# A change to a kernel

A Trainium2 kernel in raw Bass. Each change is traced through the code before it is run; then its result is given, and at the end why.

## The inputs

From the reference program:

~~~python
D_MODEL = 1024
BATCH = 1
SEQ = 256
DEPTH = 2
DEC_BATCH = 8
DEC_SEQ = 4
PAST_LEN = 2048
PAGE_SIZE = 128
D_MIX = D_MODEL
D_A = D_MIX // 4
D_B = D_MIX // 4
D_C = D_MIX // 4
D_D = D_MIX - D_A - D_B - D_C
CONV_A_W = 31
CONV_C_W = 3
CHUNK = 128
N_HEADS_B = 4
HD_B = D_B // N_HEADS_B
POOL_WINDOWS = (2, 4, 8, 16)
N_POOL_GROUPS = 4
POOL_GC = D_D // N_POOL_GROUPS
POOL_PAST = 15
D_IN = 2 * D_A + 2 * D_B + 3 * D_C + D_D
SPLIT_POINTS = (D_A, 2 * D_A, 2 * D_A + D_B, 2 * D_A + 2 * D_B, 2 * D_A + 2 * D_B + D_C,
                2 * D_A + 2 * D_B + 2 * D_C, 2 * D_A + 2 * D_B + 3 * D_C)
D_FF = (7 * D_MODEL) // 2
N_EXPERTS = 8
TOP_K = 2
MOE_BLOCK = 128
N_DENSE = (DEPTH + 1) // 2
N_MOE = DEPTH // 2
ALPHA = (2.0 * DEPTH) ** 0.25
BETA = (8.0 * DEPTH) ** -0.25
LN_EPS = 1e-5
kernel_name = "hymba_conv_gmlp_pool_deepnorm_decode"
~~~

The reference program's inputs, by name, type and shape:

~~~text
x_prompt: float32 [1, 256, 1024]
x_sample: float32 [8, 4, 1024]
state_conv_a: float32 [2, 8, 30, 256]
state_conv_c: float32 [2, 8, 2, 256]
state_pool_d: float32 [2, 8, 15, 256]
ln_in_g: float32 [1024]
ln_in_b: float32 [1024]
w_in: float32 [2, 1024, 2048]
conv_a_w: float32 [2, 31, 256]
conv_a_b: float32 [2, 256]
ln_a_g: float32 [2, 256]
ln_a_b: float32 [2, 256]
ln_v_g: float32 [2, 256]
ln_v_b: float32 [2, 256]
w_s: float32 [2, 4, 128, 128]
b_s: float32 [2, 4, 128]
conv_c_w: float32 [2, 3, 256]
w_pool: float32 [2, 4, 64, 64]
pool_scale: float32 [2, 256]
w_out: float32 [2, 1024, 1024]
ln_mix_g: float32 [2, 1024]
ln_mix_b: float32 [2, 1024]
w_ff_gate: float32 [1, 1024, 3584]
w_ff_up: float32 [1, 1024, 3584]
w_ff_down: float32 [1, 3584, 1024]
w_router: float32 [1, 1024, 8]
w_e_gate: float32 [1, 8, 1024, 3584]
w_e_up: float32 [1, 8, 1024, 3584]
w_e_down: float32 [1, 8, 3584, 1024]
ln_ffn_g: float32 [2, 1024]
ln_ffn_b: float32 [2, 1024]
~~~

## The kernel

This version passes the check below. Parts that the changes do not touch are left out, as marked.

~~~python
from contextlib import ExitStack
import numpy as np
import concourse.bass as bass
from concourse import mybir
ALU = mybir.AluOpType
ACT = mybir.ActivationFunctionType
AX_X = mybir.AxisListType.X
F32 = mybir.dt.float32
F32R = mybir.dt.float32r
I32 = mybir.dt.int32
U32 = mybir.dt.uint32
P = 128
DEPTH, D_MODEL, SEQ, DEC_BATCH, DEC_SEQ = 2, 1024, 256, 8, 4
N_SAMPLE = DEC_BATCH * DEC_SEQ
TOKENS = SEQ + N_SAMPLE
KB = D_MODEL // P
MB = 2
# ... lines 18 to 22 left out
D_FF, N_EXPERTS = 3584, 8
# ... lines 24 to 26 left out
TT = 3
TC = TOKENS + 2
XW = 304
TILE_ROWS = [P, P, TOKENS - 2 * P]
# ... lines 31 to 41 left out
W = 128
# ... lines 43 to 71 left out
    at = 2 * KB + layer * VEC_LAYER
# ... lines 73 to 78 left out
    at = 0
# ... lines 80 to 84 left out
def build(nc, t_in, t_out):
    ctx = ExitStack()
    with ctx:
        def sb(name, shape, dt=F32):
            return ctx.enter_context(nc.sbuf_tensor(name, shape, dt))
        def sem(name):
            return ctx.enter_context(nc.semaphore(name))
# ... lines 92 to 94 left out
        x_hi = sb("x_hi", [P, KB, XW], F32R)
        x_lo = sb("x_lo", [P, KB, XW], F32R)
        ad_hi = sb("ad_hi", [P, 2 * TOKENS], F32R)
        ad_lo = sb("ad_lo", [P, 2 * TOKENS], F32R)
        h_at = (nc.sbuf_base + 31) // 32 * 32
        h = sb("h", [P, KB, TOKENS])
        assert h_at + 2 * 4 * KB * W <= nc.sbuf_base
        r = sb("r", [P, KB, TOKENS])
        ybuf = sb("ybuf", [P, KB * TOKENS])
        ext_at = (nc.sbuf_base + 31) // 32 * 32
# ... lines 105 to 107 left out
        assert ext_at + 2 * 4 * KB * W <= nc.sbuf_base
        work_at = (nc.sbuf_base + 31) // 32 * 32
        work = sb("work", [P, FB * TOKENS])
        assert nc.sbuf_base == work_at + 4 * FB * TOKENS
# ... lines 112 to 114 left out
        odd_at = nc.sbuf_base + (P - nc.sbuf_base) % 512
        ws_t = sb("ws_t", [P, DEPTH, HEADS, CHUNK])
        ws_s = sb("ws_s", [N_SAMPLE, DEPTH, HEADS, N_SAMPLE])
        assert odd_at + 2 * 4 * GB * W <= nc.sbuf_base
        num_at = (nc.sbuf_base + 4 * TT * W + 31) // 32 * 32
        bs = sb("bs", [P, DEPTH, MB, TOKENS])
# ... lines 121 to 128 stand in the diff
        w_router = sb("w_router", [P, KB, N_EXPERTS])
        rstd_at = (nc.sbuf_base + 31) // 32 * 32
        rstd_bc = sb("rstd_bc", [P, TC])
        assert nc.sbuf_base == rstd_at + 4 * TC
        scat = nc.alloc_sbuf_tensor_at("scat0", [P, TOKENS], F32R, offset=rstd_at)
        var_tok = sb("var_tok", [P, TT])
        rstd_tok = sb("rstd_tok", [P, TT])
# ... lines 136 to 138 left out
        x_rows = nc.alloc_sbuf_tensor_at("x_rows", [P, 2, D_MODEL], F32, offset=h_at)
        r_tok = nc.alloc_sbuf_tensor_at("r_tok", [P, TT, D_MODEL], F32, offset=h_at + 2 * 4 * D_MODEL)
        token_rows = nc.dram_tensor("token_rows", [TT * P + TABLED * W, D_MODEL], F32, kind="Internal").ap()
        bank = [ctx.enter_context(nc.psum_tensor(f"bank{i}", [P, 512], F32)) for i in range(8)]
        def part(buf, at, *dims):
            n = int(np.prod(dims))
            v = buf[:, at:at + n]
            if len(dims) == 2:
                v = v.rearrange("p (a b) -> p a b", a=dims[0])
            if len(dims) == 3:
                v = v.rearrange("p (a b c) -> p a b c", a=dims[0], b=dims[1])
            return v, at + n
        at = 0
        acc_a_w, at = part(work, at, MB, TC)
        sig_w, at = part(work, at, MB, TC)
        gv_w, at = part(work, at, MB, TC)
        gu_w, at = part(work, at, MB, TC)
        cc_w, at = part(work, at, MB, TC)
        acc_a, sig, gv, gu, cc = (v[:, :, 0:TOKENS] for v in (acc_a_w, sig_w, gv_w, gu_w, cc_w))
        vn, at = part(work, at, MB, TOKENS)
        sq_s, at = part(work, at, MB, TOKENS)
        acc_c, at = part(work, at, MB, LEN_C)
        sum_a, at = part(work, at, MB, LEN_D)
        sum_b, at = part(work, at, MB, LEN_D)
        v_tok, at = part(work, at, TT, MB * P)
        acc_p, at = part(work, at, MB, SEQ)
        last_prod, at = part(work, at, SEQ)
# ... lines 166 to 183 left out
        r_sum_ffn, _ = part(ybuf, sum_at, TOKENS)
# ... lines 185 to 187 left out
        at = 0
        gate_e, at = part(work, at, 2, GC)
        sel_w, _ = part(bs[:, :, :, :].rearrange("p l b t -> p (l b t)"), 0, TT, W)
        def over_work(name, shape):
            nonlocal at
            t = nc.alloc_sbuf_tensor_at(name, shape, F32R, offset=work_at + 4 * at)
            at += int(np.prod(shape[1:]))
            assert at <= FB * TOKENS
# ... lines 196 to 199 left out
        at = 0
# ... lines 201 to 203 left out
        xs_hi, xs_lo = slots_of(x_hi), slots_of(x_lo)
        y_hi = [nc.alloc_sbuf_tensor_at(f"y_hi{e}", [P, KB, W], F32R, offset=o) for e, o in enumerate((ext_at, h_at))]
        y_lo = [nc.alloc_sbuf_tensor_at(f"y_lo{e}", [P, KB, W], F32R, offset=o + 4 * KB * W)
                for e, o in enumerate((ext_at, h_at))]
        y_rows = [nc.alloc_sbuf_tensor_at(f"y_rows{e}", [P, D_MODEL], F32, offset=ext_at + 4 * D_MODEL * e) for e in range(2)]
        mix_rows = [[x_rows[:, 0, :], x_rows[:, 1, :]], [y_rows[0][:, :], y_rows[1][:, :]], [x_rows[:, 0, :], x_rows[:, 1, :]]]
        tok_rows = [x_rows[:, 0, :], x_rows[:, 1, :], r_tok[:, 2, :]]
        scat = [scat, nc.alloc_sbuf_tensor_at("scat1", [P, TOKENS], F32R, offset=-(-pool_at // 128) * 128)]
        odd_hi = nc.alloc_sbuf_tensor_at("odd_hi", [P, GB * W], F32R, offset=odd_at)
        odd_lo = nc.alloc_sbuf_tensor_at("odd_lo", [P, GB * W], F32R, offset=odd_at + 4 * GB * W)
# ... lines 214 to 229 stand in the diff
        row_stats, at = part(ybuf, at, TT, 12)
        row_mean_var, at = part(ybuf, at, TT, 2)
        less_mean_rstd, at = part(ybuf, at, TT)
        logit_bias, at = part(ybuf, at, TT, N_EXPERTS)
        top_value, at = part(ybuf, at, TT, 8)
        top_index, at = part(ybuf, at, TT, 8)
        top_index = top_index.bitcast(U32)
        top_no, at = part(ybuf, at, TT, 2)
        chosen_wide, at = part(ybuf, at, 4 * N_EXPERTS)
        chosen = chosen_wide[:, 0:TT * N_EXPERTS].rearrange("p (t e) -> p t e", t=TT)
        cand_pos, at = part(ybuf, at, TT, CAND)
        cand_gate, at = part(ybuf, at, TT, CAND)
        col, at = part(ybuf, at, 8, TT)
        row_sum, at = part(ybuf, at, 2 * TT)
        less_mean, at = part(ybuf, at, TT)
        sq_sum, at = part(ybuf, at, TT)
        halves, at = part(ybuf, at, TT, 2)
        carrier, at = part(ybuf, at, 3 * TT)
        counts, at = part(ybuf, at, N_EXPERTS)
        is_extra, at = part(ybuf, at, CAND)
        extra_rank, at = part(ybuf, at, CAND)
        picked, at = part(ybuf, at, MAX_EXTRA, CAND)
        tmp, at = part(ybuf, at, max(MAX_EXTRA, CAND) * CAND)
        tab_f, at = part(ybuf, at, 1 + MAX_EXTRA)
        assert at <= KB * TOKENS
# ... lines 255 to 258 left out
        ident = const("ident")
        before = const("before")
# ... lines 261 to 283 left out
        proj_ready, r_ready, r_summed = sem("proj_ready"), sem("r_ready"), sem("r_summed")
        gate_ready, up_ready, silu_done, act_done = (sem("gate_ready"), sem("up_ready"),
                                                     sem("silu_done"), sem("act_done"))
        down_chunk = sem("down_chunk")
        st_a, st_c, st_d, st_v, st_y = sem("st_a"), sem("st_c"), sem("st_d"), sem("st_v"), sem("st_y")
        router_set, bias_logits = sem("router_set"), sem("bias_logits")
        logits_ready, logits_out, logits_turned = sem("logits_ready"), sem("logits_out"), sem("logits_turned")
        r_turned, tok_stats, mix_var, mix_rstd = sem("r_turned"), sem("tok_stats"), sem("mix_var"), sem("mix_rstd")
        mean_rstd_ready, tok_full, x_full = sem("mean_rstd_ready"), sem("tok_full"), sem("x_full")
        gb_in, rows_scaled, top_diff = sem("gb_in"), sem("rows_scaled"), sem("top_diff")
# ... lines 294 to 300 stand in the diff
        y_rows_free = sem("y_rows_free")
        mix_rows_in = [sem(f"mix_rows_in{t}") for t in range(TT)]
        rows_mixed, y_turned, y_even, y_odd = sem("rows_mixed"), sem("y_turned"), sem("y_even"), sem("y_odd")
        less_mean_done, tok_sq, tok_var = sem("less_mean_done"), sem("tok_sq"), sem("tok_var")
        tok_rstd, tok_normed = sem("tok_rstd"), sem("tok_normed")
        slot_row_ready, x_rows_in = sem("slot_row_ready"), sem("x_rows_in")
        route, tanh_done, chosen_ready, pos_ready = (sem("route"), sem("tanh_done"),
# ... lines 308 to 373 left out
        SCATTER_BANKS = [6, 7, 1, 2, 3, 0]
# ... lines 375 to 381 left out
        D_ORDER = [0, 6, 7, 4, 5, 2, 3, 1]
# ... lines 383 to 388 left out
        def _(sp):
# ... lines 390 to 436 left out
        def _(pe):
            mm = nc.tensor.matmul
# ... lines 439 to 480 left out
            def pair_sums(name, x, sq, pair, pair_sq, use):
                n = LNS.index(name)
                pe.wait_ge(pair, use)
                mm(bank[MEAN_BANK[name]][:, 0:TOKENS], ones[:, :], x, start=True, stop=True).then_inc(ln_mean, 1)
# ... lines 485 to 503 left out
            def first_k(name, outs):
                pe.wait_ge(in_hi_done, in_cuts(name) + 1)
                for out, c, at in outs:
                    for n, w in enumerate((w_hi, w_lo)):
                        mm(out, w[cut_no(c) % SPLIT][:, at:at + P], x_hi[:, 0, 0:TC], start=(n == 0), stop=False,
                           skip_group_check=True)
                pe.wait_ge(in_lo_done, in_cuts(name) + 1)
                for out, c, at in outs:
                    mm(out, w_hi[cut_no(c) % SPLIT][:, at:at + P], x_lo[:, 0, 0:TC], start=False, stop=False,
                       skip_group_check=True)
            def z_first_chunk(c0, i, norm=None):
# ... lines 515 to 519 left out
                for turn, (w, x) in enumerate(order):
# ... lines 521 to 528 left out
                    for k in range(KB):
# ... lines 530 to 535 left out
                        for n in range(FPC * i, FPC * (i + 1)):
                            at = k * FPC * P + Z_BLOCKS[n] % FPC * P
                            last = mm(bank[n][:, 0:TC], w_slots[w][:, at:at + P], x_parts[x][:, k, 0:TC],
                                      start=(turn == 0 and k == 0), stop=(turn == 2 and k == KB - 1),
                                      skip_group_check=True)
# ... lines 541 to 583 left out
            def mixer(layer, c0, norm):
# ... lines 585 to 630 left out
                def project(d, j):
                    c = c1 + j
                    for kk in range(FPC):
                        k = Y_ORDER[j * FPC + kk]
                        at = kk * D_MODEL + d * P
                        last = mm(bank[(6 + d) % 8][:, 0:TOKENS], ring[c % SLOTS][:, at:at + P], y[:, k, :],
                                  start=(j == 0 and kk == 0), stop=(j == KB // FPC - 1 and kk == FPC - 1),
                                  skip_group_check=True)
# ... lines 639 to 652 left out
                if layer:
                    pe.wait_ge(router_set, 4)
# ... lines 655 to 662 left out
                for j in range(3):
                    project(D_ORDER[7], j).then_inc(w_out_done, 1)
# ... lines 665 to 670 left out
                norm = ln_sums(f"mix{layer}", r, sq_l, lambda b: pe.wait_ge(r_ready, 2 * KB * layer + KB))
# ... lines 672 to 727 left out
            norm = ln_sums("ffn0", r, sq_l, lambda b: pe.wait_ge(r_ready, KB + b + 1))
            next(norm)
            c, norm = mixer(1, c, norm)
            def turn_rows(half):
                pe.wait_ge(r_ready, 2 * KB + (5 if half else KB))
                for t in range(TT):
                    rows = TILE_ROWS[t]
                    for j in range(4):
                        last = nc.tensor.transpose(bank[TURN_BANKS[half][t]][0:rows, j * P:(j + 1) * P],
                                                   r[:, 4 * half + j, t * P:t * P + rows], ident)
# ... lines 738 to 760 stand in the diff
            mm(bank[7][:, 0:32], before[:, :], chosen_wide[:, 0:32], start=True, stop=False, skip_group_check=True)
            for t in range(1, TT + 1):
                last = mm(bank[7][:, 8 * t:32], ones[:, :], chosen_wide[:, 0:32 - 8 * t], start=False, stop=(t == TT),
                          skip_group_check=True)
            last.then_inc(pos_ready, 1)
            keep_warm(1, 4)
            def first_bank(k):
                return bank[k // 2][:, k % 2 * 2 * W:(k % 2 + 1) * 2 * W]
            def gather_first():
                pe.wait_ge(pad_ready, 2)
                for half in range(2):
                    for t in range(TT):
# ... lines 773 to 775 left out
                        for k in range(4 * half, 4 * half + 4):
                            mm(first_bank(k), h_tok_hi[:, t, k * P:(k + 1) * P], sel[:, t, :],
                               start=(t == 0 and k % 2 == 0), stop=False, skip_group_check=True)
                    for k in range(4 * half, 4 * half + 4):
                        for t in range(TT):
                            pe.wait_ge(h_tok_lo_done, TT * half + t + 1)
                            last = mm(first_bank(k), h_tok_lo[:, t, k * P:(k + 1) * P], sel[:, t, :], start=False,
                                      stop=(t == TT - 1 and k % 2 == 1), skip_group_check=True)
# ... lines 784 to 810 left out
            def parts(out, hi, lo, w_at, columns, first, last):
                slot = (CUT0 + w_at) % SPLIT
                for n, (x, w) in enumerate(((hi, w_hi), (hi, w_lo), (lo, w_hi))):
                    ins = mm(out, x, w[slot][:, columns], start=(first and n == 0), stop=(last and n == 2),
                             skip_group_check=True)
# ... lines 816 to 825 left out
            def item(i, e, x_from, after, x_next=None, tabled=False):
# ... lines 827 to 895 left out
                for q in range(2):
                    for n, (t, half) in enumerate(SCATTERED):
# ... lines 898 to 900 left out
                        out, to = bank[SCATTER_BANKS[n]][0:rows, :], scat[q][:, t * P:t * P + rows]
                        mm(out, to, y_hi[q][:, 4 * half:4 * half + 4, :], start=(q == 0), stop=False, skip_group_check=True)
                        last = mm(out, to, y_lo[q][:, 4 * half:4 * half + 4, :], start=False, stop=(q == 1),
                                  skip_group_check=True)
# ... lines 905 to 925 left out
        def _(act):
            A = nc.scalar.activation
# ... lines 928 to 930 left out
            def ln_squares(name, x, sq):
                for b in range(LN_BLOCKS[name]):
                    act.wait_ge(ln_xc, LN_AT[name] + b + 1)
                    A(sq[:, b, :], x[:, b, :], ACT.Square).then_inc(ln_sq, 1)
# ... lines 935 to 948 left out
            def cut(c):
# ... lines 950 to 957 left out
                A(w_hi[n % SPLIT][:, :], ring[c % SLOTS][:, :], ACT.Copy).then_inc(hi_done, 1)
            def bias_parts(bias):
                A(x_hi[:, :, TOKENS:TOKENS + 1], vec[:, bias:bias + KB].unsqueeze(2), ACT.Copy).then_inc(bias_hi, 1)
            def scaled_hi(name, x, g, first=0, last=KB):
                for b in range(first, last):
                    act.wait_ge(ln_xc, LN_AT[name] + b + 1)
                    A(x_hi[:, b, 0:TOKENS], x[:, b, :], ACT.Copy, scale=vec[:, g + b:g + b + 1]).then_inc(in_hi_done, 1)
# ... lines 965 to 969 left out
            def mixer(layer, c0):
# ... lines 971 to 993 left out
                def side_prods(n):
                    tap = DVE_TAPS + n
                    for b in range(MB):
                        if n == 0:
                            to = acc_p[:, b, :]
                        else:
                            to = tap_prod[n % 2][b]
                        if n >= 3:
                            act.wait_ge(side_sum, MB * (SIDE_TAPS - 1) * layer + MB * (n - 3) + b + 1)
                        A(to, ext_a[:, b, tap:tap + SEQ], ACT.Copy, scale=v_at("conv_a_w", layer, tap * MB + b)).then_inc(side_prod, 1)
# ... lines 1004 to 1032 left out
                A(v_tok[:, 0:2, :], bank[6][:, :].rearrange("p (t n) -> p t n", t=2), ACT.Copy).then_inc(v_tok_act, 1)
                act.wait_ge(v_turned, 2 * layer + 2)
                A(v_tok[0:N_SAMPLE, 2, :], bank[7][0:N_SAMPLE, 0:MB * P], ACT.Copy).then_inc(v_tok_act, 1)
# ... lines 1036 to 1058 left out
            A(w_hi[0][:, 0:CH // 2], ring[0][:, 0:CH // 2], ACT.Copy).then_inc(half_hi, 1)
# ... lines 1060 to 1069 left out
            def hidden_hi(f):
# ... lines 1071 to 1073 left out
                A(ad_hi[:, f % 2 * TOKENS:(f % 2 + 1) * TOKENS], act_d[:, f, :], ACT.Copy).then_inc(act_hi_done, 1)
# ... lines 1075 to 1077 left out
            for g in range(GROUPS):
                for f in range(FPC * g, FPC * (g + 1)):
                    act.wait_ge(gate_scaled, f + 1)
                    A(gate_d[:, f % 2, :], gate_d[:, f % 2, :], ACT.Silu,
# ... lines 1082 to 1093 left out
                if g == 1:
                    act.wait_ge(up_ready, FB)
                    bias_parts(vec_at("ln_ffn_b", 0))
                if g:
                    cut(DOWN_AT + g + 2)
            scaled_hi("ffn0", r, vec_at("ln_ffn_g", 0))
# ... lines 1100 to 1108 stand in the diff
                rows = TILE_ROWS[t]
                A(tok_rows[t][0:rows, half * 512:(half + 1) * 512], bank[TURN_BANKS[half][t]][0:rows, :], ACT.Identity,
                  scale=rstd_tok[0:rows, t:t + 1], bias=less_mean_rstd[0:rows, t:t + 1]).then_inc(tok_full, 1)
            def row_hi(t, half):
                rows = TILE_ROWS[t]
                A(h_tok_hi[0:rows, t, half * 512:(half + 1) * 512], bank[TURN_BANKS[half][t]][0:rows, :], ACT.Identity,
# ... lines 1115 to 1121 stand in the diff
            for t in range(TT):
                row_hi(t, 1)
            for t in range(TT):
                row_full(t, 1)
            def first_full(q):
                act.wait_ge(gathered, q + 1)
                if q >= 2:
                    act.wait_ge(x_lo_done, q - 1)
                for k in range(2):
                    last = A(gate_e[:, q % 2, k * 2 * W:(k + 1) * 2 * W],
# ... lines 1132 to 1134 left out
            def pair_hi(p, q):
                act.wait_ge(gathered, 4 * p + q + 1)
                A(xs_hi[:, :, 2 * q:2 * q + 2, :], bank[2 + q % 2][:, :].rearrange("p (k e n) -> p e k n", k=2, e=2),
                  ACT.Copy).then_inc(x_hi_done, 1)
            def tokens_full(n, half):
                act.wait_ge(gathered, 4 * PAIRS + 2 * (n - N_EXPERTS) + half + 1)
                for k in range(4):
                    last = A(gate_e[:, half, k * W:(k + 1) * W], bank[4 + half][:, k * W:(k + 1) * W], ACT.Identity,
# ... lines 1143 to 1149 left out
            A(col[:, 2, :], col[:, 2, :], ACT.Tanh, scale=0.5).then_inc(tanh_done, 1)
            for s in (st_a, st_c, st_d):
                act.wait_ge(s, 64 * DEPTH)
            def table_result(i):
                act.wait_ge(chunk_done, i * CPI + SPLIT + CPI)
                act.wait_ge(y_rows_free, i + 1)
                for half in range(2):
                    A(y_rows[i % 2][:, 512 * half:512 * half + 512], bank[4 + half][:, :], ACT.Copy).then_inc(y_out, 1)
            def item(i, e, after, x_next=None, n_items=None, tabled=False, held=False):
                for p in range(CPI + 1):
                    for kind, g in before_split(p):
                        if kind == "silu":
# ... lines 1162 to 1164 left out
                            A(gate_e[:, g % 2, :], bank[2 * (g % 2)][:, :], ACT.Silu).then_inc(e_silu, 1)
                        if kind == "parts":
                            act.wait_ge(a_turned, i * E_GROUPS + g + 1)
                            A(a_hi[g % 2], bank[6][:, :].rearrange("p (f n) -> p f n", f=GB),
                              ACT.Copy).then_inc(a_hi_done, 1)
                    if CUT_AHEAD <= p < CPI:
                        item_arrived(act, i, p)
                        act.wait_ge(chunk_done, i * CPI + p + 1)
                        A(w_hi[(CUT0 + p) % SPLIT][:, :], ring[(START + p) % SLOTS][:, :], ACT.Copy).then_inc(hi_done, 1)
# ... lines 1174 to 1178 left out
                def cut_next():
                    for p in range(CUT_AHEAD):
                        item_arrived(act, i + 1, p)
                        act.wait_ge(chunk_done, i * CPI + CPI + p + 1)
                        A(w_hi[(CUT0 + p) % SPLIT][:, :], ring[(START + p) % SLOTS][:, :], ACT.Copy).then_inc(hi_done, 1)
# ... lines 1184 to 1193 left out
                for half in range(2):
                    A(y_hi[e][:, 4 * half:4 * half + 4, :], bank[4 + half][:, :].rearrange("p (k n) -> p k n", k=4),
                      ACT.Copy, scale=slot_gate[:, e:e + 1]).then_inc(y_hi_done, 1)
# ... lines 1197 to 1219 left out
        def _(dve):
# ... lines 1221 to 1232 left out
            def cut(c):
# ... lines 1234 to 1237 left out
                V.tensor_tensor(w_lo[n % SPLIT][:, :], ring[c % SLOTS][:, :], w_hi[n % SPLIT][:, :].bitcast(F32),
                                ALU.subtract).then_inc(lo_done, 1)
            def bias_parts(bias):
                n = DEFERRED_BIAS.index(bias)
                dve.wait_ge(bias_hi, n + 1)
                V.tensor_tensor(x_lo[:, :, TOKENS:TOKENS + 1], vec[:, bias:bias + KB].unsqueeze(2),
                                x_hi[:, :, TOKENS:TOKENS + 1].bitcast(F32), ALU.subtract).then_inc(bias_lo, 1)
            def scaled_lo(name, x, g, b):
                dve.wait_ge(in_hi_done, in_cuts(name) + b + 1)
                V.scalar_tensor_tensor(out=x_lo[:, b, 0:TOKENS], in0=x[:, b, :], scalar=vec[:, g + b:g + b + 1],
                                       in1=x_hi[:, b, 0:TOKENS].bitcast(F32), op0=ALU.mult,
                                       op1=ALU.subtract).then_inc(in_lo_done, 1)
# ... lines 1250 to 1285 left out
            def residual(use, before, order=range(KB), summed=None):
                dve.wait_ge(h_done, KB * (DEFERRED.index(before) + 1))
                r_sum = None if summed is None else r_sums[use]
                for n, d in enumerate(order):
                    dve.wait_ge(proj_ready, KB * use + n + 1)
                    V.scalar_tensor_tensor(out=r[:, d, :], in0=h[:, d, :], scalar=ALPHA,
                                           in1=bank[(6 + d) % 8][:, 0:TOKENS], op0=ALU.mult,
                                           op1=ALU.add).then_inc(r_ready, 1)
                    last = KB // 2 - 1 if before == "mix0" else KB - 2
                    if summed is not None and 0 < n <= last:
                        dve.wait_ge(r_ready, KB * use + n + 1)
# ... lines 1297 to 1300 left out
            def mixer(layer, c0):
# ... lines 1302 to 1331 left out
                def sample_sums():
                    for b in range(MB):
                        dve.wait_ge(prods, MB * layer + b + 1)
                        V.tensor_reduce(sample_cols(acc_a[:, b, :]), prod_s[layer][b], AX_X, ALU.add).then_inc(summed_s, 1)
                def pooling():
# ... lines 1337 to 1350 left out
                    def less_token(b):
# ... lines 1352 to 1362 left out
                        V.tensor_tensor(dd[:, b, 0:ramp], dd[:, b, 0:ramp], ext_d[:, b, start:start + ramp],
                                        ALU.subtract).then_inc(pooled, 1)
# ... lines 1365 to 1503 left out
            residual(0, "in", D_ORDER, 0)
# ... lines 1505 to 1511 left out
            g, b = vec_at("ln_mix_g", 1), vec_at("ln_mix_b", 1)
            for out, at in ((router_g, g), (router_b, b)):
                V.tensor_tensor(out[:, :, :], w_router[:, :, :],
                                vec[:, at:at + KB].unsqueeze(2).broadcast_to([P, KB, N_EXPERTS]),
                                ALU.mult).then_inc(router_set, 1)
            dve.wait_ge(router_set, 2)
# ... lines 1518 to 1529 stand in the diff
                at = f % 2 * TOKENS
                V.tensor_tensor(ad_lo[:, at:at + TOKENS], act_d[:, f, :], ad_hi[:, at:at + TOKENS].bitcast(F32),
                                ALU.subtract).then_inc(act_lo_done, 1)
            for g in range(GROUPS):
                for f in range(FPC * g, FPC * (g + 1)):
                    dve.wait_ge(gate_ready, f + 1)
                    if f >= 2:
# ... lines 1537 to 1566 left out
            dve.wait_ge(ln_rs, LNS.index("ffn0") + 1)
            cut(DOWN_AT + GROUPS + 2)
            keep_rstd("ffn0")
            mixer(1, DOWN_AT + GROUPS)
            residual(2, "ffn0", D_ORDER)
            dve.wait_ge(bias_logits, 1)
            V.tensor_copy(router_b[:, 0:2, :], bank[7][:, 300:316].rearrange("p (a e) -> p a e", a=2)).then_inc(router_set, 1)
# ... lines 1574 to 1580 stand in the diff
                    dve.wait_ge(r_turned, (0 if half else TT) + t + 1)
                    V.bn_stats(out=row_stats[0:rows, t, 6 * half:6 * half + 6],
                               in_=bank[TURN_BANKS[half][t]][0:rows, :]).then_inc(tok_stats, 1)
            for t in range(TT):
                rows = TILE_ROWS[t]
                dve.wait_ge(tok_stats, 2 + TT + t + 1)
                V.bn_aggr(out=row_mean_var[0:rows, t, :], in_=row_stats[0:rows, t, :]).then_inc(tok_stats, 1)
            dve.wait_ge(tok_stats, 2 + 3 * TT)
            V.tensor_scalar(var_tok[:, :], row_mean_var[:, :, 1], LN_EPS, None, ALU.add).then_inc(mix_var, 1)
            steps = [0]
            def step(ins):
                steps[0] += 1
                ins.then_inc(route, 1)
                dve.wait_ge(route, steps[0])
            def over_experts(v):
                return v.unsqueeze(2).broadcast_to([P, TT, N_EXPERTS])
            rank8 = const("rank8").unsqueeze(1).broadcast_to([P, TT, N_EXPERTS])
            def row_part(n):
                t, half = TURNS[n]
                rows, columns = slice(0, TILE_ROWS[t]), slice(half * 512, (half + 1) * 512)
                return tok_rows[t][rows, columns], (rows, t, columns)
            def tokens_low(*turns):
                for n in turns:
                    full, at = row_part(n)
# ... lines 1605 to 1628 stand in the diff
            for t in range(TT):
                last = V.max_index(out=top_index[:, t, :], in_max=top_value[:, t, :], in_values=logit[:, t, :])
            step(last)
            step(V.tensor_copy(top_no[:, :, :], top_index[:, :, 0:2]))
            step(V.tensor_tensor(hot[:, :, :, :],
                                 const("expert_no", TT).unsqueeze(1).broadcast_to([P, 2, TT, N_EXPERTS]),
                                 top_no.rearrange("p t c -> p c t").unsqueeze(3).broadcast_to([P, 2, TT, N_EXPERTS]),
                                 ALU.is_equal))
            V.tensor_tensor(chosen[:, :, :], hot1, hot2, ALU.add).then_inc(chosen_ready, 1)
            V.tensor_tensor(col[:, 2, :], top_value[:, :, 1], top_value[:, :, 0], ALU.subtract).then_inc(top_diff, 1)
# ... lines 1639 to 1642 left out
            step(V.scalar_tensor_tensor(out=item_p, in0=bank[7][:, 0:24].rearrange("p (t e) -> p t e", t=TT),
                                        scalar=1.0, in1=chosen[:, :, :], op0=ALU.add, op1=ALU.mult))
            step(V.tensor_scalar(item_p, item_p, -1.0, None, ALU.add))
            def select(*columns):
                for e, column in enumerate(columns):
                    for t in range(TT):
                        rows = TILE_ROWS[t]
# ... lines 1650 to 1652 left out
            def select_half(p, e):
                column = 2 * p + e
                for t in range(TT):
                    rows = TILE_ROWS[t]
# ... lines 1657 to 1660 left out
            for t in range(TT):
                V.tensor_tensor(sel[:, t, :].rearrange("p (e n) -> p e n", e=2),
                                const("slot").unsqueeze(1).broadcast_to([P, 2, W]),
                                item_pos[:, t, 0:2].unsqueeze(2).broadcast_to([P, 2, W]), ALU.is_equal).then_inc(sel_ready, 1)
# ... lines 1665 to 1714 left out
                step(V.tensor_tensor(square, const("earlier", CAND),
                                     is_extra[:, :].unsqueeze(1).broadcast_to([P, CAND, CAND]), ALU.mult))
# ... lines 1717 to 1771 left out
            def pair_lo(p, q):
                dve.wait_ge(x_hi_done, 4 * p + q + 1)
                V.tensor_tensor(xs_lo[:, :, 2 * q:2 * q + 2, :],
                                bank[2 + q % 2][:, :].rearrange("p (k e n) -> p e k n", k=2, e=2),
                                xs_hi[:, :, 2 * q:2 * q + 2, :].bitcast(F32), ALU.subtract).then_inc(x_lo_done, 1)
            def tokens_parts(n, half):
# ... lines 1778 to 1781 left out
                V.tensor_tensor(xs_lo[:, 1, 4 * half:4 * half + 4, :], full,
                                xs_hi[:, 1, 4 * half:4 * half + 4, :].bitcast(F32), ALU.subtract).then_inc(x_lo_done, 1)
            for q in range(4):
# ... lines 1785 to 1788 left out
                V.tensor_tensor(xs_lo[:, :, 2 * q:2 * q + 2, :], full, xs_hi[:, :, 2 * q:2 * q + 2, :].bitcast(F32),
                                ALU.subtract).then_inc(x_lo_done, 1)
# ... lines 1791 to 1801 left out
            def item(i, e, after, x_next=None, n_items=None, beside=iter(()), tabled=False):
# ... lines 1803 to 1810 left out
                for p in range(CPI + 1):
                    for kind, g in before_split(p):
                        if kind == "act":
# ... lines 1814 to 1817 left out
                            if g == 0 and not tabled:
                                dve.wait_ge(sel_turned, i + 1)
                                V.tensor_scalar(scat[e][:, :], bank[7][:, 0:TOKENS], 0.0, None, ALU.is_gt)
                                V.tensor_reduce(slot_gate[:, e:e + 1], bank[7][:, 0:TOKENS], AX_X, ALU.max).then_inc(scat_ready, 1)
# ... lines 1822 to 1827 left out
                        if kind == "parts":
                            dve.wait_ge(a_hi_done, i * E_GROUPS + g + 1)
                            V.tensor_tensor(a_lo[g % 2], bank[6][:, :].rearrange("p (f n) -> p f n", f=GB),
                                            a_hi[g % 2].bitcast(F32), ALU.subtract).then_inc(a_lo_done, 1)
                    if CUT_AHEAD <= p < CPI:
                        dve.wait_ge(hi_done, i * CPI + CUT0 + p + 1)
                        V.tensor_tensor(w_lo[(CUT0 + p) % SPLIT][:, :], ring[(START + p) % SLOTS][:, :],
                                        w_hi[(CUT0 + p) % SPLIT][:, :].bitcast(F32), ALU.subtract).then_inc(lo_done, 1)
# ... lines 1836 to 1845 left out
                def cut_next():
                    for p in range(CUT_AHEAD):
                        dve.wait_ge(hi_done, i * CPI + CPI + CUT0 + p + 1)
                        V.tensor_tensor(w_lo[(CUT0 + p) % SPLIT][:, :], ring[(START + p) % SLOTS][:, :],
                                        w_hi[(CUT0 + p) % SPLIT][:, :].bitcast(F32), ALU.subtract).then_inc(lo_done, 1)
# ... lines 1851 to 1857 left out
                for half in range(2):
                    dve.wait_ge(y_hi_done, i * 2 + half + 1)
                    V.scalar_tensor_tensor(out=y_lo[e][:, 4 * half:4 * half + 4, :],
# ... lines 1861 to 1863 left out
                                           op1=ALU.subtract).then_inc(y_lo_done, 1)
# ... lines 1865 to 1886 left out
            V.tensor_copy(row_num[:, :, :], const("row_no").unsqueeze(2).broadcast_to([P, TT, 2])).then_inc(row_num_set, 1)
# ... lines 1888 to 1903 left out
            def norm_rows(t):
                rows = TILE_ROWS[t]
                dve.wait_ge(tok_rstd, t + 1)
                V.tensor_scalar(r_tok[0:rows, t, :], r_tok[0:rows, t, :], less_mean[0:rows, t:t + 1],
                                rstd_tok[0:rows, t:t + 1], ALU.add, ALU.mult).then_inc(tok_normed, 1)
# ... lines 1909 to 1919 left out
        def _(pool):
            G = nc.gpsimd
            def layer_norm_root(name):
                n = LNS.index(name)
                pool.wait_ge(ln_ve, n + 1)
                G.tensor_tensor(rstd_tok[:, :], var_tok[:, :], minus_half[:, :], ALU.pow).then_inc(ln_rs, 1)
            G.memset(w_pool[:, :, :, :], 0.0).then_inc(pool_set, 1)
            pool.wait_ge(pool_set, 1)
            arrived(pool, 0)
            G.tensor_copy(w_hi[0][:, CH // 2:CH], ring[0][:, CH // 2:CH]).then_inc(hi_done, 1)
            def load_past(layer):
                for ext, past, src, done in ((ext_a, PAST_A, "past_a", past_a), (ext_c, PAST_C, "past_c", past_c),
                                             (ext_d, POOL_PAST, "past_d", past_d)):
                    for b in range(MB):
                        v = samples_of(ext, b, past, 0, past)
                        s = t_in[src][layer, b * P:(b + 1) * P]
                        for half in range(2):
                            lo = 4 * half
                            G.dma_start(v[:, lo:lo + 4, :], s[:, lo:lo + 4, :]).then_inc(done, 16)
# ... lines 1939 to 1958 left out
            def store_rows(layer, ext, past, name, done):
                for b in range(MB):
                    G.dma_start(t_out[name + "_p"][layer, b * P:(b + 1) * P], ext[:, b, SEQ:SEQ + past]).then_inc(done, 16)
                    G.dma_start(t_out[name + "_s"][layer, b * P:(b + 1) * P],
                                samples_of(ext, b, past, DEC_SEQ, DEC_SEQ + past)).then_inc(done, 16)
            for layer in range(DEPTH):
# ... lines 1965 to 1972 left out
                for b in range(MB):
                    G.dma_start(t_out["v_p"][layer, b * P:(b + 1) * P], vn[:, b, SEQ - CHUNK:SEQ]).then_inc(st_v, 16)
                    G.dma_start(t_out["v_s"][layer, b * P:(b + 1) * P], vn[:, b, SEQ:TOKENS]).then_inc(st_v, 16)
                for n in range(1, SIDE_TAPS):
                    for b in range(MB):
# ... lines 1978 to 1980 left out
                        G.tensor_tensor(acc_p[:, b, :], acc_p[:, b, :], tap_prod[n % 2][b], ALU.add).then_inc(side_sum, 1)
# ... lines 1982 to 1988 left out
                    for s in (st_a, st_c, st_d):
                        pool.wait_ge(s, 64 * (layer + 1))
                    pool.wait_ge(z_dve, 6 * (layer + 1))
                    load_past(layer + 1)
                if layer + 1 == DEPTH:
                    for s in (st_a, st_c, st_d, st_v):
# ... lines 1995 to 2004 stand in the diff
                    pool.wait_ge(mix_var, 1)
                    G.tensor_tensor(rstd_tok[:, :], var_tok[:, :], minus_half[:, :], ALU.pow).then_inc(mix_rstd, 1)
                    pool.wait_ge(pad_ready, 2)
                    pool.wait_ge(gb_in, 32)
                    pool.wait_ge(pad_ready, 2)
                    G.dma_start(token_rows[TOKENS:TT * P, :], h_tok_hi[TILE_ROWS[2]:P, 2, :].bitcast(F32)).then_inc(rows_out, 16)
                    for t in range(TT):
                        rows = TILE_ROWS[t]
                        pool.wait_ge(rows_staged, t + 1)
                        G.dma_start(token_rows[t * P:t * P + rows, :], r_tok[0:rows, t, :]).then_inc(rows_out, 16)
                    pool.sem_inc(y_rows_free, 2)
                    pool.wait_ge(rows_out, 16 + 16 * TT)
                    def fetch(out, at, done, n=TT * P):
                        G.indirect_dma_start(out=out, out_offset=None, in_=token_rows[0:n, :],
                                             in_offset=bass.IndirectOffsetOnAxis(at, 0)).then_inc(done, 16)
                    for i in range(TABLED):
# ... lines 2021 to 2027 left out
                        G.dma_start(token_rows[at:at + W, :], y_rows[i % 2][:, :]).then_inc(y_rows_out, 16)
# ... lines 2029 to 2072 left out
    c["earlier"] = np.tile(np.tril(np.ones((CAND, CAND)), -1).reshape(-1), (P, 1))
# ... lines 2074 to 2081 left out
    rows = np.concatenate([x["x_prompt"].reshape(SEQ, D_MODEL), x["x_sample"].reshape(N_SAMPLE, D_MODEL)])
# ... lines 2083 to 2119 left out
~~~

## The check

Each version is built for the chip and then run in the instruction-level simulator with its race detector on. The run must end, and the outputs must be finite and agree with the reference within bounds. A version can fail by a data race, a semaphore race, a deadlock, NaN or inf, wrong values, a read of memory that it has not written, or a refusal by the build. The simulator fills memory that was never written with NaN and refuses most reads of bytes that still belong to an earlier tile. The race detector takes semaphore waits and drains, with what follows from them, as order. Queue order serves between TensorE's matmuls and transposes, except in the row-tile case below; on another engine it does not order a compute instruction's write after an earlier compute instruction's read, whatever the distance. It also counts as data races, when nothing orders them, two engines on one PSUM bank and 32-partition quadrant, reads included; two matmuls from different row tiles of one tiling mode into one bank and quadrant; and two Pool instructions in which different Q7 cores both read or both write the same 16 partitions, the cores being counted from each operand's start partition. A wait on an engine's compute instruction covers its earlier compute instructions. Most reads of SBUF or PSUM bytes last written under another tensor's name are refused, padding included.

## Change 1, to the kernel above

~~~diff
--- before.py
+++ after.py
@@ -121,8 +121,6 @@
         assert num_at + 32 + 8 * TT <= nc.sbuf_base
         row_num = nc.alloc_sbuf_tensor_at("row_num", [P, TT, 2], F32R, offset=num_at)
         token_row = nc.alloc_sbuf_tensor_at("token_row", [P, 2, TT], U32, offset=num_at + 32)
-        assert num_at + 128 + 4 * KB * 2 * N_EXPERTS <= nc.sbuf_base
-        router_parts = nc.alloc_sbuf_tensor_at("router_parts", [P, KB, 2 * N_EXPERTS], F32R, offset=num_at + 128)
         pool_at = (nc.sbuf_base + 31) // 32 * 32
         w_pool = sb("w_pool", [P, DEPTH, MB, P])
         assert pool_at + 128 + 4 * TOKENS <= nc.sbuf_base
@@ -214,16 +212,18 @@
         a_hi = [v[:, 0:GB * W].rearrange("p (f n) -> p f n", f=GB) for v in (ad_hi, odd_hi)]
         a_lo = [v[:, 0:GB * W].rearrange("p (f n) -> p f n", f=GB) for v in (ad_lo, odd_lo)]
         bs_first = bs[:, 0, :, :].rearrange("p b t -> p (b t)")
-        router_g, router_at = part(bs_first, 0, KB, N_EXPERTS)
-        router_b, router_at = part(bs_first, router_at, KB, N_EXPERTS)
+        router_b, router_at = part(bs_first, 0, KB, N_EXPERTS)
         router_sums, router_at = part(bs_first, router_at, 2, N_EXPERTS)
-        two_halves, _ = part(bs_first, router_at, N_EXPERTS)
+        four_groups, router_at = part(bs_first, router_at, N_EXPERTS)
+        router_wide, router_at = part(bs_first, router_at, KB, 32)
+        router_g = router_wide[:, :, 0:N_EXPERTS]
+        assert router_at <= MB * TOKENS
         at = OWN_AT
         slot_gate, at = part(ybuf, at, 2)
         item_pos, at = part(ybuf, at, TT, N_ITEMS)
         item_gate, at = part(ybuf, at, TT, N_ITEMS)
         logit, at = part(ybuf, at, TT, N_EXPERTS)
-        logit_t, at = part(ybuf, at, TOKENS)
+        logit_t, at = part(ybuf, at, TT * P)
         key, at = part(ybuf, at, TT, N_EXPERTS)
         hot, at = part(ybuf, at, 2, TT, N_EXPERTS)
         hot1, hot2 = hot[:, 0, :, :], hot[:, 1, :, :]
@@ -294,7 +294,6 @@
         h_tok_hi_done, h_tok_lo_done = sem("h_tok_hi_done"), sem("h_tok_lo_done")
         pad_ready, r_start = sem("pad_ready"), sem("r_start")
         counts_out = sem("counts_out")
-        r_hi_done, r_lo_done = sem("r_hi_done"), sem("r_lo_done")
         rows_staged, rows_out, row_sums = sem("rows_staged"), sem("rows_out"), sem("row_sums")
         row_num_set = sem("row_num_set")
         y_out, y_rows_out, token_row_ready = sem("y_out"), sem("y_rows_out"), sem("token_row_ready")
@@ -738,23 +737,19 @@
                     last.then_inc(r_turned, 1)
             turn_rows(1)
             turn_rows(0)
-            pe.wait_ge(router_set, 7)
+            pe.wait_ge(router_set, 5)
             for n, k in enumerate(D_ORDER):
-                pe.wait_ge(r_hi_done, n + 1)
-                mm(bank[1][0:2 * N_EXPERTS, 0:TOKENS], router_parts[:, k, :], x_hi[:, k, 0:TOKENS], start=(n == 0), stop=False,
-                   skip_group_check=True)
-            for n, k in enumerate(D_ORDER):
-                pe.wait_ge(r_lo_done, n + 1)
-                last = mm(bank[1][0:N_EXPERTS, 0:TOKENS], router_parts[:, k, 0:N_EXPERTS], x_lo[:, k, 0:TOKENS], start=False,
-                          stop=(n == KB - 1), skip_group_check=True)
+                pe.wait_ge(r_ready, 2 * KB + n + 1)
+                to = 32 * (n % 4)
+                last = mm(bank[1][to:to + 32, 0:TOKENS], router_wide[:, k, :], r[:, k, :], start=(n < 4), stop=(n >= 4),
+                          skip_group_check=True)
             last.then_inc(logits_ready, 1)
-            pe.wait_ge(router_set, 8)
             keep_warm(7, 3)
             pe.wait_ge(logits_out, 1)
+            pe.wait_ge(tok_stats, 2)
             for t in range(TT):
-                rows = TILE_ROWS[t]
-                last = mm(bank[7][0:rows, 64 + t * 8:64 + t * 8 + 8], logit_t[0:2 * N_EXPERTS, t * P:t * P + rows],
-                          two_halves[0:2 * N_EXPERTS, :], start=True, stop=True)
+                last = mm(bank[7][:, 64 + t * 8:64 + t * 8 + 8], logit_t[:, t * P:(t + 1) * P], four_groups[:, :],
+                          start=True, stop=True)
             last.then_inc(logits_turned, 1)
             keep_warm(1, 8)
             pe.wait_ge(chosen_ready, 1)
@@ -1100,9 +1095,8 @@
             ln_squares("ffn0", r, sq_l)
             cut(DOWN_AT + GROUPS + 2)
             mixer(1, DOWN_AT + GROUPS)
-            for n, d in enumerate(D_ORDER):
-                act.wait_ge(r_ready, 2 * KB + n + 1)
-                A(x_hi[:, d, 0:TOKENS], r[:, d, :], ACT.Copy).then_inc(r_hi_done, 1)
+            act.wait_ge(logits_ready, 1)
+            A(logit_t[:, 0:TOKENS], bank[1][:, 0:TOKENS], ACT.Copy).then_inc(logits_out, 1)
             act.wait_ge(st_v, 128)
             act.wait_ge(mean_rstd_ready, 1)
             def row_full(t, half):
@@ -1115,7 +1109,6 @@
                   scale=rstd_tok[0:rows, t:t + 1], bias=less_mean_rstd[0:rows, t:t + 1]).then_inc(h_tok_hi_done, 1)
             for t in range(TT):
                 if t == 2:
-                    act.wait_ge(logits_ready, 1)
                     act.wait_ge(pad_ready, 2)
                 row_full(t, 0)
                 row_hi(t, 0)
@@ -1518,12 +1511,9 @@
             for n, v in enumerate((router_b, router_g)):
                 V.tensor_reduce(router_sums[:, n, :], v[:, :, :].rearrange("p k e -> p e k"), AX_X,
                                 ALU.add).then_inc(router_set, 1)
-            V.tensor_copy(router_parts[:, :, 0:N_EXPERTS], router_g[:, :, :]).then_inc(router_set, 1)
-            V.tensor_tensor(two_halves[0:2 * N_EXPERTS, :], ident[0:2 * N_EXPERTS, 0:N_EXPERTS],
-                            ident[0:2 * N_EXPERTS, N_EXPERTS:2 * N_EXPERTS], ALU.add).then_inc(router_set, 1)
-            dve.wait_ge(router_set, 6)
-            V.tensor_tensor(router_parts[:, :, N_EXPERTS:2 * N_EXPERTS], router_g[:, :, :],
-                            router_parts[:, :, 0:N_EXPERTS].bitcast(F32), ALU.subtract).then_inc(router_set, 1)
+            V.memset(router_wide[:, :, N_EXPERTS:32], 0.0)
+            V.tensor_reduce(four_groups[:, :], ident.rearrange("p (j e) -> p e j", j=4)[:, 0:N_EXPERTS, :], AX_X,
+                            ALU.add).then_inc(router_set, 1)
             dve.wait_ge(st_v, 64)
             def hidden_lo(f):
                 dve.wait_ge(act_hi_done, f + 1)
@@ -1574,7 +1564,7 @@
             dve.wait_ge(r_turned, 1)
             V.memset(row_mean_var[:, :, :], 1.0).then_inc(tok_stats, 1)
             V.memset(chosen_wide[:, :], 0.0)
-            V.memset(logit[:, :, :], 0.0).then_inc(tok_stats, 1)
+            V.memset(logit_t[:, TOKENS:TT * P], 0.0).then_inc(tok_stats, 1)
             for half in (1, 0):
                 for t in range(TT):
                     rows = TILE_ROWS[t]
@@ -1605,24 +1595,19 @@
                     dve.wait_ge(tok_full, n + 1)
                     dve.wait_ge(h_tok_hi_done, n + 1)
                     V.tensor_tensor(h_tok_lo[at], full, h_tok_hi[at].bitcast(F32), ALU.subtract).then_inc(h_tok_lo_done, 1)
-            dve.wait_ge(logits_ready, 1)
-            V.tensor_copy(logit_t[0:2 * N_EXPERTS, :], bank[1][0:2 * N_EXPERTS, 0:TOKENS]).then_inc(logits_out, 1)
+            def to_experts(v):
+                return v.unsqueeze(1).broadcast_to([P, TT, N_EXPERTS])
+            dve.wait_ge(router_set, 6)
+            step(V.tensor_tensor(logit_bias[:, :, :], over_experts(row_mean_var[:, :, 0]), to_experts(router_b[:, 1, :]),
+                                 ALU.mult))
+            dve.wait_ge(logits_turned, 1)
+            step(V.tensor_tensor(logit[:, :, :], bank[7][:, 64:64 + TT * N_EXPERTS].rearrange("p (t e) -> p t e", t=TT),
+                                 logit_bias[:, :, :], ALU.subtract))
             dve.wait_ge(mix_rstd, 1)
             V.scalar_tensor_tensor(out=less_mean_rstd[:, :], in0=row_mean_var[:, :, 0], scalar=-1.0, in1=rstd_tok[:, :],
                                    op0=ALU.mult, op1=ALU.mult).then_inc(mean_rstd_ready, 1)
-            dve.wait_ge(mean_rstd_ready, 1)
-            dve.wait_ge(router_set, 8)
-            for t in range(TT):
-                last = V.scalar_tensor_tensor(out=logit_bias[:, t, :], in0=router_b[:, 1, :], scalar=less_mean_rstd[:, t:t + 1],
-                                              in1=router_b[:, 0, :], op0=ALU.mult, op1=ALU.add)
-            step(last)
-            dve.wait_ge(logits_turned, 1)
-            for t in range(TT):
-                rows, at = TILE_ROWS[t], 64 + t * N_EXPERTS
-                last = V.scalar_tensor_tensor(out=logit[0:rows, t, :], in0=bank[7][0:rows, at:at + N_EXPERTS],
-                                              scalar=rstd_tok[0:rows, t:t + 1], in1=logit_bias[0:rows, t, :],
-                                              op0=ALU.mult, op1=ALU.add)
-            step(last)
+            step(V.tensor_tensor(logit[:, :, :], logit[:, :, :], over_experts(rstd_tok[:, :]), ALU.mult))
+            step(V.tensor_tensor(logit[:, :, :], logit[:, :, :], to_experts(router_b[:, 0, :]), ALU.add))
             for t in range(TT):
                 last = V.max(out=top_value[:, t, :], in_=logit[:, t, :])
             step(last)
@@ -1995,10 +1980,6 @@
                         pool.wait_ge(s, 64 * DEPTH)
                     for n in range(2):
                         G.dma_start(y_rows[n][:, :], t_in["mix_gb"][n]).then_inc(gb_in, 16)
-                    for n, d in enumerate(D_ORDER):
-                        pool.wait_ge(r_hi_done, n + 1)
-                        G.tensor_tensor(x_lo[:, d, 0:TOKENS], r[:, d, :], x_hi[:, d, 0:TOKENS].bitcast(F32),
-                                        ALU.subtract).then_inc(r_lo_done, 1)
                     pool.wait_ge(r_turned, 1)
                     for v in (h_tok_hi, h_tok_lo):
                         G.memset(v[:, 2, :].bitcast(F32), 0.0).then_inc(pad_ready, 1)
~~~

### Trace

1. The diff, in order:
   - SBUF: `router_parts` goes. `router_b` moves to offset 0 of `bs_first`, and `four_groups` and `router_wide` [P, KB, 32] are added. `logit_t` grows from 288 to 384 columns.
   - Semaphores `r_hi_done` and `r_lo_done` go.
   - PE: logits become plain F32 matmuls of `router_wide` and `r` into four quadrants of bank 1. `wait_ge(router_set, 8)` goes. `wait_ge(tok_stats, 2)` is added after `logits_out`. The turn uses all 128 rows.
   - ACT: the eight copies of `r` into `x_hi` go. ACT now copies bank 1 to `logit_t`, and the `logits_ready` wait moves up.
   - DVE: setup of the new operands, a memset of the `logit_t` tail, and new logit arithmetic.
   - Pool: the `x_lo` subtraction goes.

2. Space. `router_b` takes 64 elements, `router_sums` 16, `four_groups` 8 and `router_wide` 8 * 32 = 256. The sum is 344, and the assert allows MB * TOKENS = 576. `ybuf` grows by 96 floats net and has its own assert against 2304; the sum of its parts rests on constants left out.

3. `router_set` counts. Two products give 2, two reduces give 4, and `four_groups` gives 5. After `residual(2, ...)` the copy `V.tensor_copy(router_b[:, 0:2, :], bank[7][:, 300:316]...)` gives 6. The mixer's `wait_ge(router_set, 4)`, PE's new 5 and DVE's new 6 all match. The memset of `router_wide[:, :, 8:32]` has no increment, but the reduce that follows it on DVE does, and a wait covers earlier instructions. All 32 columns are therefore written before PE reads them.

4. New matmuls. For n=0, k=0 and the output is bank 1 partitions 0:32. For n=3, k=4 and it is 96:128, both with start. For n=4, k=5 and it returns to 0:32 without start. For n=7, k=1, at 96:128 with stop. Could one start clear another group's bits? The Trainium skill's PSUM page limits the clear to bank times written quadrants, so the four groups are independent. All use 128 contraction rows, so there is one row tile. Each quadrant holds two k blocks, eight useful columns and 24 zero ones.

5. Arithmetic. `ident` viewed as `p (j e) -> p e j` with j=4 has e = 32. Summing j for e below 8 gives 1 where p mod 32 equals e. The turn therefore adds the four quadrants into each expert. DVE then forms (raw - mean * sum_g) * rstd + b, with index 1 the gain sum as before. This equals the old raw * rstd - mean * rstd * sum_g + b. Values hold.

6. Initialisation. Columns 0:288 of `logit_t` are written by ACT from all 128 partitions of bank 1, and columns 288:384 by the DVE memset. PE waits for `logits_out` 1 and `tok_stats` 2; the latter is the memset's increment. For t=2 columns 256:384 are full, so all of bank 7 columns 64:88 is written. `row_mean_var` was memset to 1.0, so `rstd_tok` is finite on padding rows too. Removing the `logit` memset leaves no hole, because the new subtraction writes the whole tensor.

7. Overwriting of `r`. `r_tok[:, 2, :]` starts at `h_at + 16384`, and `r` covers `h_at + 9216` to `h_at + 18432`, so `row_full(2, 0)` overwrites blocks 6 and 7 of `r`. PE now reads `r` directly. ACT waits for `logits_ready` before any `row_full`, so those reads are over.

8. Deadlock. PE needs `router_set` 5, set long before, and `r_ready` 24, which `turn_rows(0)` already waited for. ACT needs `logits_ready`, and PE then needs `logits_out`. DVE's memset needs only `r_turned` 1. No cycle shows.

9. The removed wait. Old PE order was: logits matmuls, `pe.wait_ge(router_set, 8)`, `keep_warm(7, 3)`. Old count 8 is exactly the DVE copy out of `bank[7][:, 300:316]`. New PE order is: logits matmuls, `keep_warm(7, 3)`, `wait_ge(logits_out, 1)`, `wait_ge(tok_stats, 2)`. Which argument of `keep_warm` is the bank? Its body is left out. The printed calls are (7, 3), (1, 8) and (1, 4); 8 is no bank of `range(8)`, so the first argument reads as the bank. Bank 1 is also sensible for (1, 8), directly after `logits_out` releases it, and for (1, 4), while bank 7 holds positions.

10. Is that DVE copy ordered before the bank 7 matmuls some other way? DVE runs `residual(2, ...)`, whose last `r_ready` is 2 * 8 + 8 = 24, then waits for `bias_logits`, then copies. PE's last knowledge of DVE before `keep_warm` is `r_ready` 24 and `router_set` 5, both issued before the copy. `logits_ready` is PE's own. `tok_stats` 2 does lie after the copy on DVE and would cover it, but PE meets that wait only after `keep_warm(7, 3)`. Nothing printed on ACT or Pool carries the copy back to PE in between.

11. The pair is therefore a DVE read of bank 7, all four quadrants, columns 300:316, against TensorE writes to bank 7. Disjoint columns would not help: the skill's PSUM page says that engines on the same bank and quadrant collide whatever the columns, and the check counts it as a race. In practice the transposes and eight F32 matmuls give DVE plenty of time, so values would likely be right, but the detector goes by order and not by elapsed time.

12. Pool. Its memsets of `h_tok_hi` and `h_tok_lo` now follow only `r_turned` 1 and the earlier store waits, where they used to follow `r_hi_done` 8 too. That drops a direct wait on ACT. `r_turned` 1 carries PE's wait for `r_ready` 21, hence the DVE chain. The placement of `h_tok_hi` is left out, so no finding rests there.

13. Weighing. Operand coverage, PSUM groups, counts and the formula close. The bank 7 read against `keep_warm(7, 3)` stays open on every schedule, with the one reservation that the body of `keep_warm` is unseen. The forecast is a data race on PSUM bank 7.

Verdict before the run: it fails with a data race (chance of passing: 13 in 100).

### Result

The version failed with a data race.

~~~text
PsumBankConflict: PSUM bank conflict (core 0): PE WRITE(bank7) and the earlier DVE READ(bank7) both use PSUM bank 7, partitions 0-31, and nothing orders them: the earlier instruction is DVE instruction #560 and engine PE is only synchronized with DVE instructions through #559.
Prior Instruction I-12804 : DVE TensorCopy wait:S[bias_logits]>=1 out=[dt.float32@bs_set:[[1152, 128], [1, 16]]] in=[dt.float32@bank7_set+300:[[512, 128], [1, 16]]]  update:S[router_set]++1
Current Instruction I-4049 :  PE Matmult out=[dt.float32@bank7_set+384:[[512, 128], [1, 128]]] in=[dt.float32@ones_set:[[128, 128], [1, 128]], dt.float32@ones_set:[[128, 128], [1, 128]]] start_tensor_calc=True stop_tensor_calc=True tile_size=(128, 128) tile_position=(0, 0) 
~~~

## Trying a fix

Steps 9 to 11 found this fault. DVE instruction #560 is their copy from `bank7` at 300 into `router_b`; the PE write of ones by ones at `bank7` column 384 confirms the bank assumed for `keep_warm(7, 3)`. The copy's count is now `router_set` 6, which PE must await first.

~~~diff
--- before.py
+++ after.py
@@ -745,4 +745,5 @@
                           skip_group_check=True)
             last.then_inc(logits_ready, 1)
+            pe.wait_ge(router_set, 6)
             keep_warm(7, 3)
             pe.wait_ge(logits_out, 1)
~~~

The sixth `router_set` increment belongs to the copy itself, so PE cannot reach `keep_warm(7, 3)` before the bank 7 read ends. The copy needs `bias_logits`, which the former count 8 needed at this same place, so no new cycle shows. No space changes. The remaining risk is a fault hidden so far, most likely Pool's earlier memsets of `h_tok_hi` and `h_tok_lo` without `r_hi_done`, whose placement is not printed. Chance of passing: 82 in 100.

The patched version passed the check.

The pass confirms that the added wait orders the copy before the keep-warm writes; the patched version was not run on a chip. It cures the fault and gives up only the freedom of `keep_warm(7, 3)` to start before the copy ends. Raising `pe.wait_ge(router_set, 5)` to 6, or moving `pe.wait_ge(tok_stats, 2)` ahead of `keep_warm(7, 3)`, would by the printed code also give the order; neither was run.

## Why change 1 failed

The rule that decides is the check's, and the Trainium skill's PSUM page gives it too: two engines conflict by bank and quadrant. Before the change, `pe.wait_ge(router_set, 8)` protected these lines, since the eighth increment was the copy's own.

On a chip, an overlap would raise `PSUM_COLLISION` and can corrupt the read. PE has twelve transposes and eight matmuls to do after `r_ready` 24, so an overlap may not occur; not run.

The trace in hindsight. The trace's forecast was right, for the real cause. Steps 9 and 10 decided it: the removed count 8 is matched to the copy, and `tok_stats` 2 is placed after the keep-warm matmuls.

Step 9 rested on a guess, since the body of `keep_warm` is left out; the message bears it out. Step 11's "values would likely be right" is timing that was not run. Step 12's doubt about where `h_tok_hi` lies, and step 2's sum for `ybuf`, rest on left-out lines. The pass of the patched version, which differs from the failing one by one wait, shows that neither fails the check.

To carry over. When a change deletes a semaphore wait, find which instructions its count covered, and check whether the waiting engine's later instructions that conflict with them still have an order after them. Between two engines in PSUM, the same bank and quadrant is enough for a conflict, even at other columns.
